# A change to a kernel

A Trainium2 kernel in raw Bass. Each change is traced through the code before it is run; then its result is given, and at the end why.

## The inputs

From the reference program:

~~~python
D_MODEL = 1024
BATCH = 1
SEQ = 512
DEPTH = 4
N_MIXERS = 3
N_A_LAYERS = (DEPTH + 2) // 3
N_B_LAYERS = (DEPTH + 1) // 3
N_C_LAYERS = DEPTH // 3
NORM_EPS = 1e-6
NEG_BIG = -1e30
LB_FLOOR = 1e-30
A_WIDTH = D_MODEL
A_HEAD_DIM = 128
A_HEADS = A_WIDTH // A_HEAD_DIM
A_CHUNK = 64
B_HEAD_DIM = 64
B_HEADS = D_MODEL // B_HEAD_DIM
B_WIDTH = B_HEADS * B_HEAD_DIM
DILATED_GROUPS = ((128, 1), (512, 4), (2048, 16))
B_N_GROUPS = len(DILATED_GROUPS)
ALIBI_MAX_EXP = 8.0
C_WIDTH = D_MODEL
C_CHUNK = 128
C_GROUPS = 8
C_GROUP_DIM = C_WIDTH // C_GROUPS
kernel_name = 'hybrid_hgrn2_dilated_gmlp'
_drawn_inputs = setup_inputs
def setup_inputs(seed: int = 0) -> dict:
    key = jax.random.key(seed)
    ks = jax.random.split(key, 16)
    nrm = jax.random.normal
    f32 = jnp.float32
    return {
        'x': nrm(ks[0], (BATCH, SEQ, D_MODEL), f32),
        'norm_w': 1.0 + 0.02 * nrm(ks[1], (DEPTH, D_MODEL), f32),
        'a_w_in': nrm(ks[2], (N_A_LAYERS, D_MODEL, 4 * A_WIDTH), f32) * D_MODEL ** -0.5,
        'a_lower_bounds': 0.1 * nrm(ks[3], (N_A_LAYERS, A_WIDTH), f32),
        'a_o_norm_w': 1.0 + 0.02 * nrm(ks[4], (N_A_LAYERS, A_HEAD_DIM), f32),
        'a_w_out': nrm(ks[5], (N_A_LAYERS, A_WIDTH, D_MODEL), f32) * A_WIDTH ** -0.5,
        'b_w_in': nrm(ks[6], (N_B_LAYERS, D_MODEL, (3 * B_N_GROUPS + 1) * B_WIDTH), f32) * D_MODEL ** -0.5,
        'b_q_norm_w': 1.0 + 0.02 * nrm(ks[7], (N_B_LAYERS, B_N_GROUPS, B_HEAD_DIM), f32),
        'b_k_norm_w': 1.0 + 0.02 * nrm(ks[8], (N_B_LAYERS, B_N_GROUPS, B_HEAD_DIM), f32),
        'b_w_out': nrm(ks[9], (N_B_LAYERS, B_WIDTH, D_MODEL), f32) * B_WIDTH ** -0.5,
        'c_w_in': nrm(ks[10], (N_C_LAYERS, D_MODEL, 3 * C_WIDTH), f32) * D_MODEL ** -0.5,
        'c_v_norm_w': 1.0 + 0.02 * nrm(ks[11], (N_C_LAYERS, C_WIDTH), f32),
        'c_v_norm_b': 0.02 * nrm(ks[12], (N_C_LAYERS, C_WIDTH), f32),
        'c_w_s': nrm(ks[13], (N_C_LAYERS, C_GROUPS, C_CHUNK, C_CHUNK), f32) * C_CHUNK ** -0.5,
        'c_b_s': 1.0 + 0.1 * nrm(ks[14], (N_C_LAYERS, C_GROUPS, C_CHUNK), f32),
        'c_w_out': nrm(ks[15], (N_C_LAYERS, C_WIDTH, D_MODEL), f32) * C_WIDTH ** -0.5,
    }
def setup_inputs(seed=0):
    import zlib
    import numpy as np
    out = dict(_drawn_inputs(seed))
    spreads = {}
    factors = {'a_lower_bounds': 8.0,
     'a_o_norm_w': 3.845,
     'b_q_norm_w': 8.0,
     'b_k_norm_w': 8.0,
     'c_v_norm_w': 8.0,
     'c_v_norm_b': 8.0}
    for name, (base, spread) in spreads.items():
        noise = np.random.default_rng([zlib.crc32(name.encode()), seed]).standard_normal(out[name].shape)
        drawn = base * np.exp(spread * noise) if base else spread * noise
        out[name] = __import__('jax').numpy.asarray(drawn.astype(out[name].dtype))
    for name, factor in factors.items():
        out[name] = (out[name] * factor).astype(out[name].dtype)
    return out
~~~

## The kernel

This version passes the check below. Parts that the changes do not touch are left out, as marked.

~~~python
from contextlib import ExitStack
import numpy as np
import concourse.bass as bass
from concourse import mybir
F32 = mybir.dt.float32
F32R = mybir.dt.float32r
U8 = mybir.dt.uint8
ALU = mybir.AluOpType
ACT = mybir.ActivationFunctionType
AX = mybir.AxisListType.X
P = 128
D = 1024
S = 512
KT = D // P
TT = S // P
HEADS = D // P
EPS = 1e-6
LB_FLOOR = 1e-30
# ... lines 19 to 28 stand in the diff
FINAL = tuple(WIDE + 1 + t for t in range(TT))
# ... lines 30 to 32 left out
QUADS = (2, 8, 32)
WINDOW = 32
# ... lines 35 to 63 left out
LAYER_IN = (HEADS * A_CHUNKS, HEADS * B_CHUNKS, C_V_CHUNKS + C_UG_CHUNKS, HEADS * A_CHUNKS)
IN0 = [sum(LAYER_IN[:n]) + OUT_CHUNKS * n for n in range(4)]
# ... lines 66 to 75 stand in the diff
    return B_RING[c]
def pair_ring(c):
    return c // 2 % 2 * HALF + c % 2
def c_ring(c):
    last = C_V_CHUNKS + C_UG_CHUNKS - 2
    if c < C_V_CHUNKS:
        return (LOWER, UPPER)[c // 4] + c % 4 // 2 * HALF + c % 2
    return pair_ring(c) if c < last else (2, 3)[c - last]
def shape_constants():
    ident = np.eye(P, dtype=np.float32)
# ... lines 86 to 91 left out
    at = 3 * WINDOW // 2
# ... lines 93 to 98 left out
    before = np.where(j >= i, j - i - P, MASKED)
# ... lines 100 to 108 left out
def build(nc, x, norm_w, a_w_in, a_lower_bounds, a_o_norm_w, a_w_out, b_w_in, b_q_norm_w, b_k_norm_w,
# ... lines 110 to 114 left out
    def sem(name):
        return ctx.enter_context(nc.semaphore(name))
    with ctx:
# ... lines 118 to 127 left out
        ident = sb("ident", [P, P])
# ... lines 129 to 137 left out
        def carve(start, *shape):
            n = int(np.prod(shape))
            assert start + n <= SCRATCH
            v = scratch[:, start:start + n]
            if len(shape) == 2:
                v = v.rearrange("p (a b) -> p a b", a=shape[0])
            if len(shape) == 3:
                v = v.rearrange("p (a b c) -> p a b c", a=shape[0], b=shape[1])
            return v, start + n
        zeros, ones_row = scratch[:, 0:P], scratch[0:1, P:2 * P]
        at = 0
        a_qq, at = carve(at, 6, S)
        a_qq = a_qq.rearrange("p (h x) s -> p h x s", h=2)
# ... lines 151 to 160 stand in the diff
        a_on, at = carve(at, TT, P)
        a_ss, at = carve(at, 3, TT)
        a_qk, at = carve(at, S + S // 2)
        a_sw, at = carve(at, TT, WINDOW)
        a_ones, at = carve(at, WINDOW)
        a_q1, at = carve(at, 2, S)
        a_q2, at = carve(at, 3, S)
        a_kt = a_q2[:, 1, 0:3 * P].rearrange("p (t c) -> p t c", t=3)
        a_mask = sb("a_mask", [P, MASKS], U8)
        at = 0
        b_qk, at = carve(at, 6, S)
        b_v0, at = carve(at, TT, P)
        b_sg, at = carve(at, S)
        b_g, at = carve(at, 2, S)
        b_lse, _ = carve(at, 2, S)
        b_s0, at = carve(at, 2, 2, 256)
        b_wt, _ = carve(at, 2, S)
        b_s1, at = carve(at, 2, 2, 256)
        b_s = (b_s0, b_s1)
        b_w, b_t = b_wt[:, 0], b_wt[:, 1]
        b_pt, at = carve(at, 2, S)
        b_p = (b_pt, b_qk[:, 0:2], b_pt, b_qk[:, 0:2])
        b_raw, at = carve(at, 3 * TT, 256)
        b_v, at = carve(at, 2, 2 * TT, P)
        b_vf, at = carve(at, S)
        b_sq, at = carve(at, S)
        b_dist, at = carve(at, 4 * P)
        b_d = b_lse[:, 0]
        b_ss, at = carve(at, 3 * TT * 4)
        b_rs, at = carve(at, 3 * TT * 4)
        b_m, at = carve(at, 4 * B_SLOTS)
        b_l, at = carve(at, 4 * B_SLOTS)
        b_rl, at = carve(at, 4 * B_SLOTS)
        b_lnl, at = carve(at, 4 * B_SLOTS)
        slope = sb("slope", [P, 48])
        at = 0
        c_v, at = carve(at, TT, D)
        c_base, at = carve(at, HEADS, P)
        c_ones, at = carve(at, P)
        c_ws, at = carve(at, HEADS, P)
        c_wt, at = carve(at, HEADS, P)
        c_bs, at = carve(at, HEADS, P)
        c_sp, at = carve(at, S)
        c_x2, at = carve(at, 2, S)
        c_z, at = carve(at, 2, S)
        c_u, at = carve(at, 2, S)
        c_g, at = carve(at, 2, S)
        c_st, at = carve(at, TT, 12)
        c_mv, at = carve(at, TT, 4)
        causal, at = carve(at, P)
        ps = [ctx.enter_context(nc.psum_tensor(f"ps{n}", [P, S], F32)) for n in (0, 1)]
        scores2 = ctx.enter_context(nc.psum_tensor("scores2", [P, 2 * S], F32))
        ps += [scores2[:, 0:S], scores2[:, S:2 * S]]
        ps += [ctx.enter_context(nc.psum_tensor(f"ps{n}", [P, S], F32)) for n in range(4, 8)]
        acc = ps[0:2]
        score = ps[2:4]
        turn = ps[4:6]
        obank = ps[6]
# ... lines 219 to 232 left out
        lo_done = sem("lo_done")
# ... lines 234 to 259 left out
        v_act = sem("v_act")
        g_act = sem("g_act")
        kf_done = sem("kf_done")
        qf_done = sem("qf_done")
# ... lines 264 to 271 stand in the diff
        kT_ready = sem("kT_ready")
# ... lines 273 to 280 left out
        o_ready = sem("o_ready")
        sq_done = sem("sq_done")
        oms_done = sem("oms_done")
# ... lines 284 to 344 left out
        def chunk(n0, per, j, par, c):
            return n0 + per * par + c + 2 * per * j
        def columns(w, col):
            return w[:, bass.ds(col, P)].rearrange("(k p) c -> p k c", p=P)
        def static(v):
            return isinstance(v, int)
# ... lines 351 to 355 left out
        def h_part(bufs, n, t, half):
            ks = slice(half * 4, half * 4 + 4)
# ... lines 358 to 365 left out
        def h_banks(n, t):
            if t == 1:
                return score
            if t == 2:
                return (obank, spare)
            return turn
# ... lines 372 to 374 left out
            return (a_k[:, side], a_k12[:, 0], a_k12[:, 1])[r]
# ... lines 376 to 381 stand in the diff
            return bank[:, k * 2 * P:(k + 1) * 2 * P]
# ... lines 383 to 397 left out
        def _(sp):
            def load(slot, src, n):
                if static(n):
                    if n >= RAW:
                        sp.wait_ge(lo_done, n - (RAW - 1))
                    sp.dma_start(raw[:, slot], src).then_inc(raw_landed[slot], 16)
                else:
                    split = sp.to_reg(n - (RAW - 1))
                    sp.dma_start(raw[:, slot], src).wait_op(lo_done, split, "sem-ge").then_inc(raw_landed[slot], 16)
            def load_columns(n0, w, cols):
                for c, col in enumerate(cols):
# ... lines 409 to 423 stand in the diff
                                col = sp.snap(col)
                            load(landed(IN0[n], per, j, par, c)[0], columns(w, col), chunk(IN0[n], per, j, par, c))
                iterations(body)
            sp.dma_start(norm_row, norm_w[0:1, :]).then_inc(s_nrow, 16)
# ... lines 428 to 434 stand in the diff
                    load_first(n, (0, 1))
                    sp.wait_ge(y_lo, KT * n)
# ... lines 437 to 443 stand in the diff
                    load_layer(n, b_w_in[0], B_PARTS)
                if n == 2:
# ... lines 446 to 448 left out
                    sp.dma_start(c_bs, c_b_s[0:1].to_broadcast([P, HEADS, P])).then_inc(s_cvec, 16)
                    load_columns(IN0[n] + RAW, c_w_in[0], [D + c * P for c in range(RAW, C_V_CHUNKS)])
# ... lines 451 to 460 left out
        def _(pool):
            pool.dma_start(ident[:], c_ident).then_inc(s_ident, 16)
# ... lines 463 to 472 left out
            def layer_a(idx):
                H0 = HEADS * idx
                def body(j, par, proj, mix, end):
                    head = j * 2 + par + H0
# ... lines 477 to 515 left out
        def _(pe):
            def feature_step(bank, ring, k, tokens=slice(0, S)):
                w = (w_hi[:, ring, k, :], w_lo[:, ring, k, :])
                h = (op_hi[:, k, tokens], op_lo[:, k, tokens])
                for p, (a, b) in enumerate(terms(w, h)):
                    last = nc.tensor.matmul(bank, a, b, start=(k == 0 and p == 0), stop=(k == KT - 1 and p == 2))
                return last
            def token_step(bank, slots, k, t, tiled=False):
                if isinstance(slots, slice):
                    w = (w_hi[:, slots, k, :], w_lo[:, slots, k, :])
                else:
                    w = tuple(half[:].rearrange("p (h s) k c -> p h s k c", h=2)[:, :, slots:slots + 2, k, :]
                              for half in (w_hi, w_lo))
                if tiled:
                    h = (e_hi[:, t, k], e_lo[:, t, k])
                else:
                    h = (op_hi[:, k, t * P:(t + 1) * P], op_lo[:, k, t * P:(t + 1) * P])
                for p, (a, b) in enumerate(terms(h, w)):
                    last = nc.tensor.matmul(bank, a, b, start=(k == 0 and p == 0), stop=(k == KT - 1 and p == 2))
                return last
# ... lines 536 to 594 left out
            def lead_in(n):
                if n:
                    transpose_x(n, 2)
                for c in range(2):
                    if n % 3 == 0:
# ... lines 600 to 602 left out
                        pe.wait_ge(lo_done, IN0[n] + c + 1)
# ... lines 604 to 610 stand in the diff
                        tile_unit(c, 0)
                    if c == 0:
                        transpose_x(n, 3 if n else 2)
                if n == 0:
                    pe.wait_ge(h_lo, 6)
                    pe.wait_ge(s_const, 16 * SMALL_CONSTANTS)
                    nc.tensor.transpose(spare[:, 0:40], vec_rows[:], ident[0:40, 0:40]).then_inc(s_vecT, 1)
                if n % 3 == 0:
                    pe.wait_ge(h_lo, 8 * n + 8)
            def tile_unit(t, part):
                cols = slice(part * 256, part * 256 + 256)
                pe.wait_ge(lo_done, IN0[1] + 2 + 2 * part)
# ... lines 623 to 629 left out
            def v_unit(n, q, t):
                u = TT * q + t
                bank = v_bank(u)
                if q == 0:
                    pe.wait_ge(lo_done, IN0[n] + 4)
# ... lines 635 to 639 left out
                for k in range(KT):
                    last = token_step(bank, (LOWER, UPPER)[q], k, t)
                last.then_inc(acc_ready, 1)
            def layer_a(n, idx):
                H0 = HEADS * idx
                def body(j, par, proj, mix, end):
                    i = j * 2 + par
# ... lines 647 to 660 stand in the diff
                            pe.wait_ge(st_step, h * 3)
                        for at, wide in ((0, S), (S, S // 2)):
                            products = a_qk[:, at:at + wide].rearrange("p (t w c) -> p w t c", t=TT, w=WINDOWS)
                            for w in range(WINDOWS):
                                to = score[0][w * WINDOW:(w + 1) * WINDOW, at // 4:(at + wide) // 4]
                                last = nc.tensor.matmul(to, a_ones, products[:, w], start=True, stop=True)
                                if at:
                                    last.then_inc(g_ready, 1)
                    def quad_scores(r):
# ... lines 670 to 690 left out
                        for t in range(TT):
                            for w in range(WINDOWS):
# ... lines 693 to 695 left out
                                to = bank[rows, at + t * 48:at + t * 48 + 48]
# ... lines 697 to 699 left out
                    def turn_k():
                        pe.wait_ge(keys_moved, h * LEVELS + LEVELS)
                        if later:
                            pe.wait_ge(kT_done, h)
                        for t in range(TT - 1):
                            last = nc.tensor.transpose(spare[:, t * P:(t + 1) * P],
                                                       k_level(2, prev)[:, t * P:(t + 1) * P], ident[:])
# ... lines 707 to 726 stand in the diff
                        last.then_inc(o_ready, 1)
                    def turn_o():
# ... lines 729 to 731 left out
                        for t in range(TT):
                            last = nc.tensor.transpose(turn[1][:, t * P:(t + 1) * P], a_on[:, t], ident[:])
                        last.then_inc(oT_ready, 1)
                    def bank_free(c):
                        first = static(i) and i == 0
                        if c == 0 and not first:
                            pe.wait_ge(v_act, i + H0)
                        if c == 1 and not first:
                            pe.wait_ge(gate_done, i + H0)
                        if c == 2:
                            pe.wait_ge(f_act, i + (H0 + 1))
                        if c == 3:
                            pe.wait_ge(q_done, i + (H0 + 1))
                    last_proj = static(i) and i == HEADS - 1
# ... lines 746 to 754 stand in the diff
                                last.then_inc(acc_ready, 1)
                    def first_tile(*ks):
                        for k in ks:
                            if k == 0:
                                pe.wait_ge(v_act, h + 1)
# ... lines 760 to 773 left out
                    def second_half(*ks):
                        for k in ks:
                            wide(n, k, (2, 3))
                    def scores():
                        own_and_pairs()
# ... lines 779 to 786 stand in the diff
                        first_tile(2)
# ... lines 788 to 793 left out
                        turn_k()
                        second_tile(5)
# ... lines 796 to 802 stand in the diff
                        second_half(3, 4)
# ... lines 804 to 831 stand in the diff
                            step()
                iterations(body)
            def layer_b(n):
                def body(j, par, proj, mix, end):
                    i = j * 2 + par
                    h = i - 1
                    prev = 1 - par
                    later = not static(h) or h > 0
                    def turn_qk(b, h=h, later=later):
                        g, part = divmod(b, 2)
# ... lines 842 to 1076 left out
        def _(act):
            def split_hi(slot, landed_at, ring, n):
                act.wait_ge(raw_landed[slot], landed_at)
                nc.scalar.activation(w_hi[:, ring], raw[:, slot], ACT.Copy).then_inc(hi_done, 1)
            def split_chunks(n0, per, j, par, chunks, ring):
                for c in chunks:
                    slot, at = landed(n0, per, j, par, c)
                    split_hi(slot, at, ring(par, c), None)
# ... lines 1085 to 1095 left out
            def square(n, t):
                if n == 0:
                    act.wait_ge(s_x[t], 16)
                else:
                    act.wait_ge(x_new, OUT_UNITS * (n - 1) + FINAL[t])
                if TT * n + t >= 2:
                    act.wait_ge(xT_done, 8 * n + 2 * t - 2)
                nc.scalar.activation(xn[:, t % 2], xt[:, t], ACT.Square,
                                     accum_out=stat[:, t:t + 1]).then_inc(ssq_done, 1)
                act.wait_ge(ssq_done, TT * n + t + 1)
                nc.scalar.activation(stat[:, 4 + t:5 + t], stat[:, t:t + 1], ACT.Sqrt, scale=1.0 / D,
                                     bias=eps[:]).then_inc(root_done, 1)
# ... lines 1108 to 1141 left out
            def set_hi(t):
# ... lines 1143 to 1145 left out
                nc.scalar.activation(spread(op_hi, t), gathered(e_hi, t), ACT.Copy).then_inc(op_hi_set, 1)
            def h_hi_part(n, t, half):
                act.wait_ge(xT_done, 8 * n + 2 * t + half + 1)
                nc.scalar.activation(h_part(hi_bufs, n, t, half), turned_part(n, t, half),
                                     ACT.Copy).then_inc(h_hi, 1)
# ... lines 1151 to 1153 left out
            def split_y(n, k):
                act.wait_ge(y_done, KT * n + k + 1)
                nc.scalar.activation(op_hi[:, k], y[:, k], ACT.Copy).then_inc(y_hi, 1)
            def output_chunks(n):
                split_out(n, (7,))
                if n + 1 < layers:
# ... lines 1160 to 1166 stand in the diff
                    later = not static(h) or h > H0
                    def gate_sigmoid():
                        act.wait_ge(acc_ready, i * 4 + A0)
                        if not static(h) or h > 0:
                            act.wait_ge(gate_done, h)
                        nc.scalar.activation(a_sig[:, 1], acc[1][:], ACT.Sigmoid).then_inc(g_act, 1)
                    def freed_y(*ks):
                        for k in ks:
                            act.wait_ge(h_free, (KT - 1) * (2 * idx) + k + 1)
# ... lines 1176 to 1187 stand in the diff
                            act.wait_ge(kv_ready, h)
                        nc.scalar.activation(a_kt, spare[:, 0:3 * P].rearrange("p (t c) -> p t c", t=3),
                                             ACT.Copy).then_inc(kT_done, 1)
                    def root(of):
                        act.wait_ge(oms_done, of + 1)
                        if not static(of) or of > 0:
                            act.wait_ge(rs_done, of)
                        nc.scalar.activation(a_ss[:, 1], a_ss[:, 0], ACT.Sqrt, scale=1.0 / P,
                                             bias=eps[:]).then_inc(oroot_done, 1)
# ... lines 1197 to 1202 left out
                    def keep_blocks():
                        act.wait_ge(g_ready, h * G_STEPS + G_STEPS)
                        act.wait_ge(sd_done, h * KEPT + 5)
                        if later:
                            act.wait_ge(o_ready, h)
                        for group, tiles, w, at in ((0, slice(0, 2), 0, 0), (1, slice(2, 4), 0, 0), (2, slice(0, 3), 1, 0),
                                                    (3, slice(3, 4), 1, 0), (3, slice(0, 4), 2, 64)):
                            wide, count = (3 - w) * WINDOW, tiles.stop - tiles.start
                            at += QUAD_AT[-1][1]
                            of = score[1][group * WINDOW:(group + 1) * WINDOW, at:at + count * wide]
# ... lines 1213 to 1224 stand in the diff
                        spread_windows()
                    if proj:
                        if static(i) and i == 0:
                            if n:
# ... lines 1229 to 1236 stand in the diff
                        if not (static(i) and i + H0 == 0):
                            act.wait_ge(kf_done, i + H0)
                        nc.scalar.activation(a_t[:, par, 0:S], acc[0][:], ACT.Sigmoid)
                        nc.scalar.activation(a_sig[:, 2], acc[0][:], ACT.Sigmoid, scale=-1.0).then_inc(f_act, 1)
                        if last_proj:
# ... lines 1242 to 1245 left out
                        act.wait_ge(acc_ready, i * 4 + (A0 + 2))
                        if not (static(i) and i + H0 == 0):
                            act.wait_ge(q_done, i + H0)
                        nc.scalar.activation(a_sig[:, 0], acc[1][:], ACT.Sigmoid).then_inc(q_act, 1)
# ... lines 1250 to 1259 stand in the diff
                        freed_y(6)
                        split_out(n, (5, 6))
                    if last_proj:
                        act.wait_ge(acc_ready, i * 4 + (A0 + 3))
# ... lines 1264 to 1282 stand in the diff
                def body(j, par, proj, mix, end):
                    i = j * 2 + par
                    h = i - 1
                    later = not static(h) or h > 0
                    prev = 1 - par
                    def qk_out(b, h=h, later=later):
# ... lines 1289 to 1293 left out
                        g, part = divmod(b, 2)
                        col = 18 + 3 * part + g
                        of, to = turn[b % 2][:], b_qk[:, b]
                        if g < 2 and static(h) and h == 0:
                            of, to = by_tile(turn[b % 2]), (tile_token, tile_residue)[g](to)
                        elif g == 0:
                            of, to = by_residue(turn[b % 2]), by_token(to)
                        nc.scalar.activation(to, of, ACT.Copy, scale=vec[:, col:col + 1]).then_inc(qkT_done, 1)
                    def v_out():
                        act.wait_ge(qkT_ready, h * B_TURNS + B_TURNS)
                        if later:
                            act.wait_ge(bo_ready, h * B_SLOTS - 2)
                        nc.scalar.activation(b_v0, turn[0][:].rearrange("p (t c) -> p t c", t=TT),
                                             ACT.Copy).then_inc(qkT_done, 1)
# ... lines 1308 to 1380 left out
                    def freed_y(k):
                        act.wait_ge(h_free, KT + k)
                        split_y(n, k)
# ... lines 1384 to 1527 left out
        def _(dve):
            def split_lo(slot, ring, n):
                dve.wait_ge(hi_done, n + 1)
                nc.vector.tensor_tensor(w_lo[:, ring], raw[:, slot], w_hi[:, ring].bitcast(F32),
                                        ALU.subtract).then_inc(lo_done, 1)
            def split_lo_chunk(n0, per, j, par, c, rings):
                split_lo(landed(n0, per, j, par, c)[0], rings(par, c), chunk(n0, per, j, par, c))
# ... lines 1535 to 1611 left out
            def bounds():
                steps = [0]
# ... lines 1614 to 1635 left out
                nc.vector.tensor_scalar(bound[:, 0], bound[:, 2], LB_FLOOR, None, ALU.max)
# ... lines 1637 to 1642 stand in the diff
                dve.wait_ge(sd_zero, idx + 1)
                def body(j, par, proj, mix, end):
                    i = j * 2 + par
                    h = i + (H0 - 1)
                    prev = 1 - par
                    later = not static(h) or h > H0
                    head = i + H0
                    def gate():
                        dve.wait_ge(g_act, h + 1)
                        nc.vector.tensor_tensor(a_gate[:, prev], acc[1][:], a_sig[:, 1], ALU.mult).then_inc(gate_done, 1)
                    def forget():
                        dve.wait_ge(f_act, i + (H0 + 1))
# ... lines 1655 to 1657 left out
                        dve.wait_ge(kf_done, i + (H0 + 1))
# ... lines 1659 to 1684 left out
                    def move_queries(n, q, of, side, before):
                        m = 1 << n
                        nb = S // (2 * m)
                        if before:
                            dve.wait_ge(queries_moved, of * MOVES + before)
                        q = q.rearrange("p (b u m) -> p b u m", u=2, m=m)[:, :, 1, :]
                        nc.vector.tensor_tensor(q, q, totals(side, m, 2)[:, :, 0].unsqueeze(2).to_broadcast([P, nb, m]),
                                                ALU.mult).then_inc(queries_moved, 1)
                    def far_queries(r):
                        m = QUADS[r]
                        nb = S // (4 * m)
                        dve.wait_ge(queries_moved, head * MOVES + r + 1)
                        q, far = (q_level(r, par)[:, x].rearrange("p (b u m) -> p b u m", u=4, m=m) for x in range(2))
                        nc.vector.tensor_tensor(far[:, :, 1:3], q[:, :, 2:4],
                                                totals(par, m, 4)[:, :, 1:3].unsqueeze(3).to_broadcast([P, nb, 2, m]),
                                                ALU.mult).then_inc(far_done, 1)
                    def farthest_queries(r):
                        m = QUADS[r]
                        nb = S // (4 * m)
                        far = q_level(r, par)[:, 1].rearrange("p (b u m) -> p b u m", u=4, m=m)
                        dve.wait_ge(far_done, head * 6 + 2 * r + 1)
                        to = far[:, :, 3]
                        if m == WINDOW:
                            to = a_q2[:, 2].rearrange("p (b u m) -> p b u m", u=4, m=m)[:, :, 1]
                        nc.vector.tensor_tensor(to, far[:, :, 2],
                                                totals(par, m, 4)[:, :, 1].unsqueeze(2).to_broadcast([P, nb, m]),
                                                ALU.mult).then_inc(far_done, 1)
# ... lines 1712 to 1732 left out
                    def keep_pairs():
                        to = a_sw.rearrange("p t (b u) -> p t b u", u=2)[:, :, :, 1]
# ... lines 1735 to 1737 left out
                    def keep_quad(r, back):
                        m = QUADS[r]
                        nb = WINDOW // (4 * m)
                        to = a_sw.rearrange("p t (b c) -> p t b c", c=4 * m)[:, :, :, back * m:]
# ... lines 1742 to 1760 left out
                    def o_squares(of):
                        dve.wait_ge(sq_done, of + 1)
                        nc.vector.tensor_reduce(a_ss[:, 0], a_sq, AX, ALU.add).then_inc(oms_done, 1)
                    def o_norm(of):
                        dve.wait_ge(oroot_done, of + 1)
                        nc.vector.reciprocal(a_ss[:, 2], a_ss[:, 1]).then_inc(rs_done, 1)
                        dve.wait_ge(rs_done, of + 1)
                        if not static(of) or of > H0:
                            dve.wait_ge(oT_ready, of)
                        nc.vector.tensor_tensor(a_on, obank[:].rearrange("p (t c) -> p t c", t=TT),
                                                a_ss[:, 2].unsqueeze(2).to_broadcast([P, TT, P]),
                                                ALU.mult).then_inc(on_done, 1)
                    def into_y():
                        dve.wait_ge(oT_ready, h)
# ... lines 1775 to 1781 stand in the diff
                                kept(n)
# ... lines 1783 to 1788 left out
                    if mix and not proj:
# ... lines 1790 to 1813 left out
                        o_squares(h)
                        o_norm(h)
                        return
# ... lines 1817 to 1823 stand in the diff
                        return
                    if mix:
# ... lines 1826 to 1828 left out
                        taken(2)
# ... lines 1830 to 1836 stand in the diff
                    for level in range(3):
                        if mix:
                            keep(5 + level)
                        decays((level,))
                    if mix:
                        move_queries(5, a_q2[:, 0], h, prev, 3)
                        move_queries(6, a_q2[:, 0], h, prev, 4)
# ... lines 1844 to 1846 left out
                    decays((5, 6))
# ... lines 1848 to 1873 stand in the diff
                dve.wait_ge(s_dist, 16)
                def body(j, par, proj, mix, end):
                    i = j * 2 + par
                    h = i - 1
                    prev = 1 - par
                    later = not static(h) or h > 0
                    def unit(u):
# ... lines 1881 to 1892 left out
                        if u < TT:
                            to = b_ss[:, 0:32].rearrange("p (g t c) -> p g t c", g=2, t=TT)[:, :, t]
# ... lines 1895 to 2193 left out
~~~

## The check

Each version is built for the chip and then run in the instruction-level simulator with its race detector on. The run must end, and the outputs must be finite and agree with the reference within bounds. A version can fail by a data race, a semaphore race, a deadlock, NaN or inf, wrong values, a read of memory that it has not written, or a refusal by the build. The simulator fills memory that was never written with NaN and refuses most reads of bytes that still belong to an earlier tile. The race detector takes semaphore waits and drains, with what follows from them, as order. Queue order serves between TensorE's matmuls and transposes, except in the row-tile case below; on another engine it does not order a compute instruction's write after an earlier compute instruction's read, whatever the distance. It also counts as data races, when nothing orders them, two engines on one PSUM bank and 32-partition quadrant, reads included; two matmuls from different row tiles of one tiling mode into one bank and quadrant; and two Pool instructions in which different Q7 cores both read or both write the same 16 partitions, the cores being counted from each operand's start partition. A wait on an engine's compute instruction covers its earlier compute instructions. Most reads of SBUF or PSUM bytes last written under another tensor's name are refused, padding included.

## Change 1, to the kernel above

~~~diff
--- before.py
+++ after.py
@@ -19,10 +19,9 @@
 RAW = 4
 HALF = 4
 SLOTS = 2 * HALF
-A_PARTS = (1, 0, 2, 3)
 B_PARTS = (0, 1, 3, 4, 2, 5, 8, 6, 7, 9)
 B_RING = (0, 1, 4, 5, 2, 6, 7, 4, 5, 3)
-A_CHUNKS, B_CHUNKS, OUT_CHUNKS = len(A_PARTS), len(B_PARTS), 8
+A_CHUNKS, B_CHUNKS, OUT_CHUNKS = 4, len(B_PARTS), 8
 OUT_RING = (0, 1, 4, 5, 2, 3, 6, 7)
 WIDE = 4
 OUT_UNITS = 2 * WIDE
@@ -66,10 +65,15 @@
 OUT0 = [IN0[n] + LAYER_IN[n] for n in range(4)]
 ACC_OF = (HEADS * A_CHUNKS, HEADS * B_BANKS, 2 * TT + C_UG_CHUNKS, HEADS * A_CHUNKS)
 ACC0 = [sum(ACC_OF[:n]) for n in range(4)]
-def a_ring(par, c):
-    return c // 2 * HALF + c % 2
-def a_last_ring(par, c):
-    return SLOTS - 1 if c == 3 else a_ring(par, c)
+def a_order(i):
+    of_v = ((2, 0), (2, 1)) if i == 0 else ((2, i + 1),) if i + 1 < HEADS else ()
+    return ((1, i), (0, i)) + of_v + ((3, i),)
+def a_number(i, part, head):
+    return sum(len(a_order(n)) for n in range(i)) + a_order(i).index((part, head))
+def a_v_slot(head):
+    return (HALF + 2, HALF)[head // 2 % 2] + head % 2
+def a_ring(part, head):
+    return (1, 0, a_v_slot(head), SLOTS - 1 if head == HEADS - 1 else 2)[part]
 def b_ring(par, c):
     return B_RING[c]
 def first_ring(c):
@@ -151,10 +155,10 @@
         a_q, a_k12 = a_qq[:, :, 0], a_qq[:, :, 2]
         a_k, at = carve(at, 2, S)
         a_t, at = carve(at, 2, 2 * S)
-        a_v, at = carve(at, 2, S)
+        a_v01, at = carve(at, 4, 2 * P)
+        a_v23, at = carve(at, 2, 2 * P)
         a_gate, at = carve(at, 2, S)
         a_sig, at = carve(at, 3, S)
-        a_vt, at = carve(at, TT, P)
         a_sd, at = carve(at, TT, P)
         a_st, at = carve(at, 3, P)
         a_sq, at = carve(at, TT, P)
@@ -264,8 +268,6 @@
         qk_done = sem("qk_done")
         q_done = sem("q_done")
         gate_done = sem("gate_done")
-        vT_ready = sem("vT_ready")
-        vT_done = sem("vT_done")
         g_ready = sem("g_ready")
         sd_done = sem("sd_done")
         sd_spread = sem("sd_spread")
@@ -376,6 +378,10 @@
         def totals(side, m, u):
             start = 2 * S - 2 * S // m
             return a_t[:, side, start:start + S // m].rearrange("p (b u) -> p b u", u=u)
+        def v_half(of):
+            return a_v23 if of % 2 else a_v01[:, of // 2 % 2 * 2:of // 2 % 2 * 2 + 2]
+        def v_tile(head, t):
+            return v_half(head // 2 * 2 + t // 2)[:, t % 2, head % 2 * P:(head % 2 + 1) * P]
         def keys_from(u):
             return P if u == 0 else 0
         def slot_half(bank, k):
@@ -409,15 +415,22 @@
                     load((n0 + c) % RAW, columns(w, col), n0 + c)
             def load_first(n, chunks):
                 for c in chunks:
-                    w, col = ((a_w_in[n // 3], A_PARTS[c] * D) if n % 3 == 0 else
+                    w, col = ((a_w_in[n // 3], a_order(0)[c][0] * D + a_order(0)[c][1] * P) if n % 3 == 0 else
                               (b_w_in[0], B_PARTS[c] * D) if n == 1 else (c_w_in[0], D + c * P))
                     load((IN0[n] + c) % RAW, columns(w, col), IN0[n] + c)
+            def load_a(n):
+                for i in range(HEADS):
+                    for c, (part, head) in enumerate(a_order(i)):
+                        if i == 0 and c < (RAW if n else 2):
+                            continue
+                        at = IN0[n] + a_number(i, part, head)
+                        load(at % RAW, columns(a_w_in[n // 3], part * D + head * P), at)
             def load_layer(n, w, parts):
                 per = len(parts)
                 def body(j, par, proj, mix, end):
                     if proj:
                         for c, part in enumerate(parts):
-                            if static(j) and j == 0 and par == 0 and c < (RAW if n else 2):
+                            if static(j) and j == 0 and par == 0 and c < RAW:
                                 continue
                             col = j * (2 * P) + (part * D + par * P)
                             if not static(col):
@@ -428,7 +441,7 @@
             for t in range(TT):
                 sp.dma_start(xt[:, t], x[0, t * P:(t + 1) * P, :]).then_inc(s_x[t], 16)
                 if t in (1, 2):
-                    load(t - 1, columns(a_w_in[0], A_PARTS[t - 1] * D), t - 1)
+                    load(t - 1, columns(a_w_in[0], a_order(0)[t - 1][0] * D), t - 1)
             for n in range(layers):
                 w_out = (a_w_out, b_w_out, c_w_out, a_w_out)[n][n // 3]
                 if n:
@@ -437,7 +450,7 @@
                     sp.dma_start(norm_b, norm_w[n:n + 1, :].to_broadcast([P, D])).then_inc(s_normw, 16)
                     load_first(n, (2, 3))
                 if n % 3 == 0:
-                    load_layer(n, a_w_in[n // 3], A_PARTS)
+                    load_a(n)
                 if n == 1:
                     sp.wait_ge(y_done, KT)
                     sp.dma_start(b_dist, c_negdist).then_inc(s_dist, 16)
@@ -604,7 +617,7 @@
                         for k in range(KT):
                             if n == 0 and c == 1 and k == KT // 2:
                                 transpose_x(0, TT - 1)
-                            feature_step(acc[c][:, 0:256], a_ring(0, c), k, slice(0, 256))
+                            feature_step(acc[c][:, 0:256], a_ring(1 - c, 0), k, slice(0, 256))
                     elif n == 2:
                         v_unit(n, 0, c)
                     else:
@@ -647,14 +660,13 @@
                     h = i + (H0 - 1)
                     prev = 1 - par
                     later = not static(h) or h > H0
-                    def turn_v():
-                        pe.wait_ge(v_act, h + 1)
-                        if later:
-                            pe.wait_ge(vT_done, h)
-                        for t in range(TT):
-                            last = nc.tensor.transpose(turn[0][:, t * P:(t + 1) * P],
-                                                       a_v[:, prev, t * P:(t + 1) * P], ident[:])
-                        last.then_inc(vT_ready, 1)
+                    def v_step(k):
+                        slot = a_v_slot(i // 2 * 2)
+                        for half in (2 * k, 2 * k + 1):
+                            t, of = divmod(half, KT)
+                            last = token_step(acc[0][:, t * 2 * P:(t + 1) * 2 * P], slice(slot, slot + 2), of,
+                                              i % 2 * 2 + t)
+                        return last
                     def own_and_pairs():
                         pe.wait_ge(qk_done, h + 1)
                         if later:
@@ -707,20 +719,20 @@
                         last.then_inc(kT_ready, 1)
                     def states():
                         pe.wait_ge(kT_done, h + 1)
-                        pe.wait_ge(vT_done, h + 1)
+                        pe.wait_ge(v_act, h // 2 * 2 + 2)
                         pe.wait_ge(sd_done, h * KEPT + KEPT)
                         for t in range(TT - 1):
-                            last = nc.tensor.matmul(score[0][:, t * P:(t + 1) * P], a_kt[:, t], a_vt[:, t],
+                            last = nc.tensor.matmul(score[0][:, t * P:(t + 1) * P], a_kt[:, t], v_tile(h - H0, t),
                                                     start=True, stop=True)
                         last.then_inc(kv_ready, 1)
-                    def values():
+                    def values(h):
                         pe.wait_ge(sd_spread, h * SPREAD + SPREAD)
                         pe.wait_ge(st_step, h * 3 + 3)
-                        if later:
+                        if h > H0:
                             pe.wait_ge(on_done, h)
                         for t in range(TT):
                             to = obank[:, t * P:(t + 1) * P]
-                            last = nc.tensor.matmul(to, a_sd[:, t], a_vt[:, t], start=True, stop=(t == 0))
+                            last = nc.tensor.matmul(to, a_sd[:, t], v_tile(h - H0, t), start=True, stop=(t == 0))
                             if t:
                                 last = nc.tensor.matmul(to, a_q2[:, 0, t * P:(t + 1) * P], a_st[:, t - 1],
                                                         start=False, stop=True)
@@ -746,9 +758,9 @@
                     def gate_bank(*ks):
                         for k in ks:
                             if k == 0:
-                                pe.wait_ge(lo_done, chunk(IN0[n], len(A_PARTS), HEADS // 2 - 1, 1, 3) + 1)
+                                pe.wait_ge(lo_done, IN0[n] + a_number(HEADS - 1, 3, HEADS - 1) + 1)
                                 pe.wait_ge(q_done, H0 + HEADS)
-                            last = feature_step(acc[1][:], a_last_ring(1, 3), k)
+                            last = feature_step(acc[1][:], a_ring(3, HEADS - 1), k)
                             if k < KT - 1:
                                 last.then_inc(h_free, 1)
                             else:
@@ -779,8 +791,8 @@
                         for r in range(len(QUADS)):
                             quad_scores(r)
                     if mix and not proj:
-                        turn_v()
                         gate_bank(3, 4, 5, 6, 7)
+                        values(h - 1)
                         scores()
                         first_tile(0, 1)
                         second_tile(0, 1)
@@ -796,7 +808,7 @@
                         turn_o()
                         states()
                         last_tile(0, 1, 2)
-                        values()
+                        values(h)
                         third_tile(0, 1, 2)
                         first_tile(6)
                         second_tile(6)
@@ -804,28 +816,31 @@
                         return
                     steps = {}
                     if mix:
-                        steps[17] = [turn_v, turn_k]
-                        steps[20] = [turn_o, states] if end else [states]
-                        steps[25] = [values]
+                        steps[17] = [turn_k]
+                        steps[26] = [turn_o, states] if end else [states]
+                        if not last_proj:
+                            steps[31] = [lambda: values(h)]
                         steps[6] = [scores]
                     if last_proj:
                         for k in range(3):
-                            steps.setdefault(24 + k, []).append(lambda k=k: gate_bank(k))
+                            steps.setdefault(24 + k, []).insert(0, lambda k=k: gate_bank(k))
                     if end and not mix:
                         steps[3] = [turn_o]
                         for k in (KT - 3, KT - 2):
                             steps[3].append(lambda k=k: wide(n, k, (2, 3)))
-                    for ks in range(len(A_PARTS) * KT):
+                    for ks in range(A_CHUNKS * KT):
                         c, k = divmod(ks, KT)
+                        part = (1, 0, 2, 3)[c]
                         if proj and static(i) and i == 0 and c < 2:
-                            last = feature_step(acc[c][:, 256:S], a_ring(par, c), k, slice(256, S))
+                            last = feature_step(acc[c][:, 256:S], a_ring(part, i), k, slice(256, S))
                             if k == KT - 1:
                                 last.then_inc(acc_ready, 1)
                         elif proj and not (last_proj and c == 3):
                             if k == 0:
-                                pe.wait_ge(lo_done, chunk(IN0[n], len(A_PARTS), j, par, c) + 1)
+                                needed = (i // 2 * 2, 2, i // 2 * 2 + 1) if c == 2 else (i, part, i)
+                                pe.wait_ge(lo_done, IN0[n] + a_number(*needed) + 1)
                                 bank_free(c)
-                            last = feature_step(acc[c % 2][:], a_ring(par, c), k)
+                            last = v_step(k) if c == 2 else feature_step(acc[c % 2][:], a_ring(part, i), k)
                             if k == KT - 1:
                                 last.then_inc(acc_ready, 1)
                         for step in steps.get(ks, ()):
@@ -1160,7 +1175,10 @@
                     act.wait_ge(out_ready, OUT_UNITS * n + WIDE)
                     split_first(n + 1, (0, 1, 2, 3) if n == 1 else (0, 1))
             def layer_a(n, idx):
-                H0, A0, per = HEADS * idx, ACC0[n], len(A_PARTS)
+                H0, A0 = HEADS * idx, ACC0[n]
+                def split_part(i, part, head):
+                    at = IN0[n] + a_number(i, part, head)
+                    split_hi(at % RAW, 16 * (at // RAW + 1), a_ring(part, head), at)
                 def body(j, par, proj, mix, end):
                     i = j * 2 + par
                     h = i + (H0 - 1)
@@ -1176,12 +1194,6 @@
                             split_y(n, k)
                     if mix and proj:
                         gate_sigmoid()
-                    def v_out():
-                        act.wait_ge(vT_ready, h + 1)
-                        if later:
-                            act.wait_ge(o_ready, h)
-                        nc.scalar.activation(a_vt, turn[0][:].rearrange("p (t c) -> p t c", t=TT),
-                                             ACT.Copy).then_inc(vT_done, 1)
                     def k_out():
                         act.wait_ge(kT_ready, h + 1)
                         if later:
@@ -1213,12 +1225,19 @@
                             last = nc.scalar.activation(a_sd[w * WINDOW:(w + 1) * WINDOW, tiles, (w + 1) * WINDOW:],
                                                         of.rearrange("p (t c) -> p t c", t=count), ACT.Copy)
                         last.then_inc(sd_spread, 1)
+                    def square(of):
+                        act.wait_ge(o_ready, of + 1)
+                        if of > 0:
+                            act.wait_ge(oms_done, of)
+                        nc.scalar.activation(a_sq, obank[:].rearrange("p (t c) -> p t c", t=TT),
+                                             ACT.Square).then_inc(sq_done, 1)
                     last_proj = static(i) and i == HEADS - 1
                     if mix and not proj:
-                        v_out()
                         freed_y(0, 1, 2)
                         gate_sigmoid()
-                        freed_y(3, 4, 5)
+                        freed_y(3, 4)
+                        square(h - 1)
+                        freed_y(5)
                         root(h - 1)
                         keep_blocks()
                         split_out(n, (4,))
@@ -1229,8 +1248,10 @@
                                 act.wait_ge(out_ready, OUT_UNITS * n)
                         else:
                             act.wait_ge(acc_ready, i * 4 + A0)
-                        ring = a_last_ring if static(i) and i == HEADS - 1 else a_ring
-                        split_chunks(IN0[n], per, j, par, (2, 3), ring)
+                        for part, head in a_order(i)[2:]:
+                            split_part(i, part, head)
+                        if end:
+                            square(h - 1)
                         act.wait_ge(acc_ready, i * 4 + (A0 + 1))
                         if not (static(i) and i < 2):
                             act.wait_ge(g_ready, i * G_STEPS + G_STEPS * (H0 - 1))
@@ -1250,10 +1271,12 @@
                         if last_proj:
                             split_out(n, (1,))
                         if mix:
-                            v_out()
                             k_out()
+                        if end:
+                            root(h - 1)
                         if not last_proj:
-                            split_chunks(IN0[n], per, j if par == 0 else j + 1, 1 - par, (0, 1), a_ring)
+                            for part in (1, 0):
+                                split_part(i + 1, part, i + 1)
                     if mix and not proj:
                         k_out()
                     if mix and not proj:
@@ -1264,19 +1287,15 @@
                         split_out(n, (2,))
                     if proj:
                         act.wait_ge(acc_ready, i * 4 + (A0 + 3))
-                        if not (static(i) and i < 2):
-                            act.wait_ge(vT_ready, i + (H0 - 1))
-                        nc.scalar.activation(a_v[:, par], acc[0][:], ACT.Copy).then_inc(v_act, 1)
+                        if i > 1:
+                            act.wait_ge(o_ready, i // 2 * 2 + H0 - (0 if i % 2 else 2))
+                        nc.scalar.activation(v_half(i), acc[0][:].rearrange("p (t c) -> p t c", t=2),
+                                             ACT.Copy).then_inc(v_act, 1)
                     if last_proj:
                         split_out(n, (3,))
-                    if mix:
-                        act.wait_ge(o_ready, h + 1)
-                        if not static(h) or h > 0:
-                            act.wait_ge(oms_done, h)
-                        nc.scalar.activation(a_sq, obank[:].rearrange("p (t c) -> p t c", t=TT),
-                                             ACT.Square).then_inc(sq_done, 1)
-                        if not last_proj:
-                            root(h)
+                    if mix and not proj:
+                        square(h)
+                        root(h)
                 iterations(body)
             def layer_b(n):
                 B0, per = ACC0[n], len(B_PARTS)
@@ -1637,6 +1656,9 @@
                 step(nc.vector.tensor_scalar(bound[:, 1], bound[:, 2], -1.0, 1.0, ALU.mult, ALU.add))
             def layer_a(n, idx):
                 H0 = HEADS * idx
+                def split_part(i, part, head):
+                    at = IN0[n] + a_number(i, part, head)
+                    split_lo(at % RAW, a_ring(part, head), at)
                 nc.vector.memset(a_ones, 1.0)
                 nc.vector.memset(a_sw, 0.0)
                 nc.vector.memset(a_sd, 0.0).then_inc(sd_zero, 1)
@@ -1775,7 +1797,6 @@
                         nc.vector.scalar_tensor_tensor(y[:, i - 2], turn[1][:], vec[:, 16 + idx:17 + idx],
                                                        a_gate[:, par], ALU.mult, ALU.mult).then_inc(y_done, 1)
                     last_proj = static(i) and i == HEADS - 1
-                    ring = a_last_ring if last_proj else a_ring
                     def keep(*which):
                         for n in which:
                             if n:
@@ -1817,7 +1838,10 @@
                     if mix:
                         gate()
                     if proj:
-                        split_lo_chunk(IN0[n], len(A_PARTS), j, par, 2, ring)
+                        for part, head in a_order(i)[2:-1]:
+                            split_part(i, part, head)
+                    if proj and end:
+                        o_squares(h - 1)
                     if not proj:
                         if end:
                             into_y()
@@ -1830,7 +1854,7 @@
                         keep(0, 1)
                         taken(3)
                         keep(2, 3, 4)
-                    split_lo_chunk(IN0[n], len(A_PARTS), j, par, 3, ring)
+                    split_part(i, 3, i)
                     if last_proj:
                         split_lo_out(n, 0)
                     forget()
@@ -1848,26 +1872,24 @@
                     pair_products()
                     if last_proj:
                         split_lo_out(n, 1)
+                    if end:
+                        o_norm(h - 1)
+                    move_queries(0, a_q[:, par], head, par, 0)
+                    far_queries(0)
+                    farthest_queries(0)
+                    if not last_proj:
+                        for part in (1, 0):
+                            split_part(i + 1, part, i + 1)
+                    next_queries(0)
+                    far_queries(1)
+                    farthest_queries(1)
                     if mix:
                         carry()
                     if end:
                         into_y()
-                    if not last_proj:
-                        for c in (0, 1):
-                            split_lo_chunk(IN0[n], len(A_PARTS), j if par == 0 else j + 1, 1 - par, c, a_ring)
-                    move_queries(0, a_q[:, par], head, par, 0)
-                    far_queries(0)
-                    farthest_queries(0)
-                    if mix and not last_proj:
-                        o_squares(h)
-                    next_queries(0)
-                    if mix and not last_proj:
-                        o_norm(h)
-                    for r in range(1, len(QUADS)):
-                        far_queries(r)
-                        farthest_queries(r)
-                        if r == 1:
-                            next_queries(1)
+                    next_queries(1)
+                    far_queries(2)
+                    farthest_queries(2)
                 iterations(body)
             def layer_b(n):
                 B0 = ACC0[n]
~~~

### Trace

1. The diff, in order.
- `A_PARTS` goes. `a_order`, `a_number`, `a_v_slot` and `a_ring(part, head)` number the layer-A weight chunks and place them in the eight w_hi/w_lo slots.
- `a_v` and `a_vt` become `a_v01` and `a_v23`; `a_gate` and `a_sig` shift. `vT_ready` and `vT_done` go.
- `v_half` and `v_tile` are new. `load_first`, `load_a` and the first loads use the new order.
- PE: `lead_in` slots; `turn_v` becomes `v_step` in acc[0]; `states` moves from step 20 to 26 and `values` from 25 to 31, with head 6's `values` moved to i=8; the gate steps are inserted first.
- ACT: `split_part`, no `v_out`, V copied with an `o_ready` wait, `square` and `root` one iteration later.
- DVE: `split_part`, early `o_squares(h - 1)`, `o_norm(h - 1)`, and `carry`/`into_y` moved behind the next splits and levels 0 and 1 of the queries.

2. Chunk numbers. `a_order(0)` is (1,0),(0,0),(2,0),(2,1),(3,0): five. i=1..6 have four each and i=7 has (1,7),(0,7),(3,7). The total is 5+24+3 = 32 = HEADS * A_CHUNKS. ACT splits `a_order(i)[2:]` and then parts 1, 0 of i+1: numbers 2,3,4,5,6, then 7,8,9,10. DVE takes `[2:-1]`, then `(3, i)`, then parts 1, 0, which is the same order. `load_first` brings numbers 0..3 for n=3, and `load_a` skips c < 4 there and c < 2 for n=0. `16 * (at // RAW + 1)` is the count for slot at % 4. Numbering is consistent.

3. Raw ring: can it stall? Chunk m waits for `lo_done` m-3. At the end of i, (0, i+1) needs the lo split of (0, i), which lies an iteration back. Chunk 4 at i=0 needs only chunk 0's. No cycle arises.

4. Weight slots. Heads 0,1 use slots 6,7; 2,3 use 4,5; 4,5 use 6,7; 6,7 use 4,5. Head 4 is split at i=3 after `acc_ready` 12, while slots 6,7 were last read by `v_step` at i=1, count 7. Head 6 enters slot 4 at i=5; its last read was at i=3, count 15, and ACT has seen 20. Slot 2 holds part 3, rewritten after `acc_ready` i*4, exactly the end of (3, i-1). (3,7) goes to slot 7, last read at i=5. Output chunks 2 and 3 go to slots 4 and 5; chunk 2's split stands after `act.wait_ge(acc_ready, i * 4 + (A0 + 3))`, the end of the last `v_step`. Output chunk 4 takes slot 2 at i=8, after (3,6). All are covered.

5. `v_step`. Halves 0..7 are tile 0 and 8..15 tile 1, so the t=0 group in columns 0:256 ends before the t=1 group's `start` clears the bank's bits. The Trainium skill (PSUM page) says that such a start clears bits and leaves the data, so the finished half survives. The operands are 128 by 128 stationary and 2x128 moving, as `token_step` already takes. `needed` gives number 3 for i=0 and (6, 2, 7) for i=7; both exist in `a_order`.

6. V buffers. The space is 1024 + 512 = 1536 words, equal to the old 1024 + 512. i=0 writes a_v01[0:2], i=1 a_v23, i=2 a_v01[2:4], i=3 a_v23, i=4 a_v01[0:2]. `v_tile(2, 3)` reads v_half(3), second tile, columns 0:128: correct. Overwrites: i=3 waits for `o_ready` H0+2, i=4 for H0+2, i=5 for H0+4, i=7 for H0+6. `values(5)` is issued at PE i=6, so the i=7 wait is met. Reads: `states` for h=2 waits for `v_act` 4, incremented by ACT at i=3; head 6 needs 8, from i=7. `values` follows `states` on PE. Closed.

7. Does the `v_act` wait at step 26 close a cycle? ACT reaches the V copy after `k_out` (step 17), `root(h - 1)` and the hi splits. `root` needs `oms_done` from the early `o_squares(h - 1)`, which needs `square(h - 1)`, which needs `o_ready` h, and PE gave that at step 31 of i-1. `turn_o` at 26 needs `o_norm(h - 1)`, which stands before `carry`. `carry` then waits for the states, and `values` at 31 takes `st_step` after that. Forward only.

8. The moved `carry`. Formerly the splits of parts 1, 0 for i+1 followed `carry`, so ACT's next write `a_t[:, par, 0:S]` was ordered behind it through `lo_done` and `acc_ready`. Now the splits come first. Is a_t then rewritten while `carry` of head i-2 may read it? In iteration i, ACT runs `square(h - 1)` first, which waits for `values(h - 1)`, which waited for `st_step` (h - 1)*3+3. At i=3 that is head 1's whole carry. The order is restored by another road; i=0 and 1 reuse no side within the layer.

9. Queries in a_q1. `next_queries(0)` now precedes `carry`, whose kv wait used to lie behind the scores. The mixed iteration already runs `move_queries(5, a_q2[:, 0], h, prev, 3)` earlier; that write must itself follow `quad_scores(2)` of h, issued after `quad_scores(1)`. The exact waits, in `keep` and `taken`, are left out; the order of those calls is unchanged.

10. `next_queries(1)` presumably writes a_q2[:, 0], which `values(h)` reads. The old `o_squares(h)` before it gave an order for i < 7. It was absent at i=7, where old `values(6)` ran at step 25 after the states and `carry` saw only the latter. That body is left out, but the old i=7 shows that it needs a wait of its own. Would such a wait on `o_ready` stall now? At i<7 `values(h)` comes at step 31, after `carry`, now placed ahead of `next_queries(1)`. At i=7, `values(6)` comes on PE at i=8 after `gate_bank(3..7)`; it needs `st_step` 21, `on_done` 6 and `sd_spread` of head 6, all from earlier in iteration 7. It proceeds. `far_queries(2)` overlaps a_kt, read by `states`, which precedes `values`.

11. Output chain. obank: `values(h)` waits for `on_done` h, made by `o_norm(h - 1)`, itself after `square` and `root`. a_sq waits for `oms_done`. a_st is rewritten by `carry(h)` after kv_ready of h, which PE raises after `values(h - 1)`, also at i=8. turn[1]: `turn_o` at i follows `o_norm`, which DVE issues after the previous `into_y`. a_sd: `keep_blocks` waits for `o_ready` h; at i=8 that is 7, and `values(6)` precedes `scores`.

12. End of the layer, i=8. ACT runs `freed_y(3, 4)` with y[0..5] made, then `square(6)` on `o_ready` 7, then `root(6)`. DVE's matching `o_squares`/`o_norm` for head 6 stand in left-out lines, as the old `root(h - 1)` requires. Head 7 follows with `square(h)` and `root(h)`. Layer 3 uses H0=8, even, so `h // 2 * 2 + 2` keeps the pairing.

13. `a_order(i)` needs a Python integer; `iterations` is left out and nothing printed contradicts that. The riskiest new access is the a_t rewrite against the later `carry`, closed by `square(h - 1)` through `o_ready` and `st_step`. The next is a_q2, resting on an unseen wait. The forecast is a pass, with the remaining doubt in those hidden waits.

Verdict before the run: it passes the check (chance of passing: 77 in 100).

### Result

The version deadlocked.

~~~text
DeadlockException: Deadlock detected!
simulate(): machine quiescent with 17 timeline(s) still parked — deadlock:
  core 0 I-1086: parked on SemWait { wait: SyncWait { sync_type: semaphore, id: 118, ant_name: Some("lo_done"), wait_mode: sem_ge_imm, wait_value: Some(6), wait_reg: None }, receive_overhead_ns: 12 }
  core 0 I-12041: parked on SemWait { wait: SyncWait { sync_type: semaphore, id: 160, ant_name: Some("queries_moved"), wait_mode: sem_ge_imm, wait_value: Some(6), wait_reg: None }, receive_overhead_ns: 7 }
  core 0 I-507: parked on SemWait { wait: SyncWait { sync_type: semaphore, id: 152, ant_name: Some("g_ready"), wait_mode: sem_ge_imm, wait_value: Some(16), wait_reg: None }, receive_overhead_ns: 8 }
[cut]
~~~

## Trying a fix

Three of the 17 waits are shown before the cut. The deciding one is `queries_moved` at 6. On DVE, `far_queries` waits for `head * MOVES + r + 1`, where `head = i + H0`, so head 0 with `r` 0 needs 1. Change 1 adds `for part, head in a_order(i)[2:-1]:` to the same body. At i=0 it takes (2, 0) and (2, 1) and leaves `head` at 1; if `MOVES` is 5, as the printed moves suggest, the wait becomes 6. DVE has made only one move, so it stops before splitting chunk 5, the sixth `lo_done`. PE's wait for part 1 of head 1 is that 6; `g_ready` 16 likely belongs to scores behind it. In layer 3 the loop would also lose `H0`. The repair must keep `head` for the whole body. Renaming the loop variable does this for every reader; the ACT body has the same slip in `[2:]`, mended too.

~~~diff
--- before.py
+++ after.py
@@ -1249,6 +1249,6 @@
                         else:
                             act.wait_ge(acc_ready, i * 4 + A0)
-                        for part, head in a_order(i)[2:]:
-                            split_part(i, part, head)
+                        for part, chunk_head in a_order(i)[2:]:
+                            split_part(i, part, chunk_head)
                         if end:
                             square(h - 1)
@@ -1839,6 +1839,6 @@
                         gate()
                     if proj:
-                        for part, head in a_order(i)[2:-1]:
-                            split_part(i, part, head)
+                        for part, chunk_head in a_order(i)[2:-1]:
+                            split_part(i, part, chunk_head)
                     if proj and end:
                         o_squares(h - 1)
~~~

With `head` left at `i + H0`, `far_queries(0)` at i=0 waits for the move just issued, and DVE goes on to split chunks 5 and 6, which PE needs. The rename alters no chunk number, slot or count. The deadlock came so early that the rest of the change has not run: the later `carry`, the reuse of `a_q2` and the end of the layer may hide a race. Their printed waits close, so a pass is more likely than not. Chance of passing: 69 in 100.

The patched version passed the check.

The pass confirms that restoring `head` on DVE ends the deadlock and lets the rest run; the patched version was not run on a chip. It cures the fault and gives up nothing of the change. "The ACT body has the same slip" is too strong: no printed line there reads `head`, and no run tested that hunk alone. "Their printed waits close" is not shown for `a_q2` or for the end of the layer: steps 10 and 12 rest them partly on left-out lines.

## Why change 1 failed

The deciding rule is Python closure scope, seen in the code: a nested function reads its enclosing body's name at the call, and a `for` loop leaves its variable bound there. Before the change, DVE's printed splits were single calls or `for c in (0, 1):`, so nothing printed rebound the name. The emitted wait cannot be met, and the Trainium skill (debugging hangs) lists unsatisfiable waits as a cause of hangs, so a chip would hang too (not run).

The trace in hindsight. Step 2 listed DVE's `[2:-1]` loop and checked only the chunk order; it says nothing of the loop variable. Step 7's "Forward only" and step 9, which looked at the query moves, never substituted a number for `head`, though its assignment and readers of it in that body, `far_queries` among them, are printed.

At i=1 the value would be 2 instead of 1. At i=7 the slice is empty and `head` stays right, so the loss of `H0` in layer 3 concerns i<7 and would make waits too low (not run).

Step 3 has a small slip: chunk (0,1) is number 6 and waits for the split of chunk 2, (2,0), in the same iteration. The description given there holds from i=1 on, and its result stands. The remaining doubt was placed in hidden waits, while the failure lay in printed lines; the patched version passed with those waits as they are.

To carry over. When a change adds a Python loop inside a kernel body, compare its loop variables with the names that the body and its nested functions read later. Where one is rebound, put the rebound value into the semaphore waits after the loop that use it.
